# A change to a kernel

A Trainium2 kernel in Tile. Each change is traced through the code before it is run; then its result is given, and at the end why.

## The inputs

From the reference program:

~~~python
D_MODEL = 1024
BATCH = 1
SEQ = 1024
DEPTH = 1
DEC_BATCH = 8
DEC_SEQ = 4
PAST_LEN = 512
PAGE_SIZE = 128
HEAD_DIM = 64
ATT_GROUPS = ((128, 1), (512, 4), (2048, 16))
HEADS_PER_GROUP = 4
N_ATT_HEADS = HEADS_PER_GROUP * len(ATT_GROUPS)
ATT_WIDTH = N_ATT_HEADS * HEAD_DIM
SSM_HEAD_DIM = 64
SSM_WIDTH = D_MODEL
SSM_HEADS = SSM_WIDTH // SSM_HEAD_DIM
SSM_STATE = 128
SSM_GROUPS = 2
SSM_HPG = SSM_HEADS // SSM_GROUPS
SSM_CONV = 4
SSM_CHUNK = 128
XBC_WIDTH = SSM_WIDTH + 2 * SSM_GROUPS * SSM_STATE
MIX_WIDTH = ATT_WIDTH + SSM_WIDTH
IN_SPLITS = (ATT_WIDTH, 2 * ATT_WIDTH, 3 * ATT_WIDTH, 3 * ATT_WIDTH + SSM_WIDTH, 3 * ATT_WIDTH + SSM_WIDTH + XBC_WIDTH)
IN_WIDTH = IN_SPLITS[-1] + SSM_HEADS
D_FF = 128 * int(math.ceil(8 * D_MODEL / 3 / 128))
FFN_CONV = 3
EPS = 1e-6
kernel_name = 'hymba_ssd_dilated_convffn_step'
~~~

The reference program's inputs, by name, type and shape:

~~~text
x_prompt: float32 [1, 1024, 1024]
x_sample: float32 [8, 4, 1024]
cache_kv0: float32 [1, 8, 128, 2, 4, 64]
cache_kv1: float32 [1, 8, 512, 2, 4, 64]
cache_kv2: float32 [1, 8, 512, 2, 4, 64]
state_ssm: float32 [1, 8, 16, 64, 128]
state_conv: float32 [1, 8, 3, 1536]
state_ffn_conv: float32 [1, 8, 2, 5632]
norm_mix: float32 [1, 1024]
w_in: float32 [1, 1024, 4880]
q_norm: float32 [1, 64]
k_norm: float32 [1, 64]
conv_w: float32 [1, 4, 1536]
conv_b: float32 [1, 1536]
dt_bias: float32 [1, 16]
a_log: float32 [1, 16]
d_skip: float32 [1, 16]
ssm_norm: float32 [1, 1024]
w_out: float32 [1, 1792, 1024]
norm_ffn: float32 [1, 1024]
w_up: float32 [1, 1024, 5632]
ffn_conv_w: float32 [1, 3, 5632]
ffn_conv_b: float32 [1, 5632]
w_down: float32 [1, 2816, 1024]
~~~

## The kernel

This version passes the check below. Parts that the changes do not touch are left out, as marked.

~~~python
import random
from collections import deque
from contextlib import ExitStack
from functools import partial
import numpy as np
import concourse.bass as bass
import concourse.tile as tile
from concourse import mybir
F32 = mybir.dt.float32
F32R = mybir.dt.float32r
AF = mybir.ActivationFunctionType
ALU = mybir.AluOpType
AX = mybir.AxisListType
PSUM = bass.MemoryType.PSUM
DRAM = bass.MemoryType.DRAM
D = 1024
S = 1024
NB = 8
NS = 32
NT = S + NS
HD = 64
# ... lines 22 to 29 left out
CH = 352
K8 = 8
WIN = 4880
QN = 256 + 16
# ... lines 34 to 85 left out
OUTS = [
    ("y_prompt", (1, S, D)),
    ("y_sample", (NB, 4, D)),
    ("kv0p", (1, 1, 128, 2, 4, HD)),
    ("kv1p", (1, 1, 512, 2, 4, HD)),
    ("kv2p", (1, 1, S, 2, 4, HD)),
# ... lines 92 to 94 left out
    ("kv0s", (1, NB, 4, 2, 4, HD)),
    ("kv1s", (1, NB, 4, 2, 4, HD)),
    ("kv2s", (1, NB, 4, 2, 4, HD)),
# ... lines 98 to 103 left out
def raw_ap(base, offset, dims):
    return bass.AP(tensor=base.tensor, offset=base.offset + offset, ap=dims)
RAW = (F32, F32R)
BUFFERS = {
    "ident": ([128, 128], F32, 1, 0, 9), "ones": ([128, 128], F32, 1, 0, 9), "neghalf": ([128, 24], F32, 1, 0, 9),
    "rb": ([128, NT], F32, 1, 2, 9), "rtok": ([128, 9], F32, 1, 0, 9), "ss": ([128, 9], F32, 1, 0, 9),
    "rr": ([128, 9], F32, 1, 6, 9), "cw": ([128, 260], F32, 1, 0, 9),
    "triu": ([128, 128], F32, 1, 0, 6), "par": ([16, 128], F32, 1, 0, 2), "pk": ([128, 256], F32, 1, 0, 7),
    "dt": ([128, 9, 16], F32, 1, 0, 7), "acum": ([128, 8, 16], F32, 1, 0, 6), "dend": ([128, 8, 16], F32, 1, 0, 6),
    "cdec": ([128, 8, 16], F32, 1, 0, 6), "acs": ([32, 16], F32, 1, 0, 7), "dtw": ([96, 16], F32, 1, 0, 7),
    "e128": ([128, 16], F32, 1, 0, 7), "cdecs": ([128, 8, 8], F32, 1, 0, 7), "dsk": ([128, 8], F32, 1, 0, 7),
    "dsk2": ([128, 16], F32, 1, 0, 1), "rT": ([9, 128], F32, 1, 0, 9),
# ... lines 116 to 133 stand in the diff
    "smt": ([16, 136], F32, 1, 2, 3), "ats": ([128, 6, NS], F32, 1, 2, 3),
    "dt_x": ([128, 9, 16], F32, 1, 1, 1), "dt_e": ([128, 9, 16], F32, 1, 1, 1), "dt_s": ([128, 9, 16], F32, 1, 1, 1),
    "dt_q": ([128, 9, 16], F32, 1, 1, 1), "dt_p": ([128, 9, 16], F32, 1, 1, 1), "na": ([128, 16], F32, 1, 1, 1),
    "acT": ([16, 128], F32, 1, 1, 1), "acTT": ([16, 512], F32, 2, 1, 1),
    "wl": ([128, D], RAW, 3, 2, 9), "wh": ([128, D], F32R, 2, 2, 9),
    "XS": ([128, K8, NT], RAW, 1, 3, 8), "zsm": ([128, K8, NS], F32, 1, 5, 7), "ssq": ([128, NT], F32, 1, 5, 9),
    "BC": ([128, 4, S], F32, 1, 3, 5), "BCs": ([128, 4, NS], F32, 1, 3, 7), "xss": ([128, K8, NS], F32, 1, 3, 7), "stc": ([128, 12, 24], F32, 1, 2, 4), "ncv": ([128, 12, 27], F32, 1, 3, 5),
# ... lines 141 to 150 left out
    "yh": ([128, K8, NT], F32R, 1, 7, 8), "yacc": ([128, K8, NT], F32, 1, 7, 9),
    "A0h": ([128, NT], F32R, 3, 6, 7), "A0l": ([128, NT], RAW, 3, 6, 7),
    "A1h": ([128, NT], F32R, 3, 7, 7), "A1l": ([128, NT], RAW, 3, 6, 7),
    "sqs": ([128, 8, 32], F32, 1, 7, 7),
    "x2h": ([128, K8, NT], F32R, 1, 8, 9), "x2l": ([128, K8, NT], F32R, 1, 8, 9),
    "sq2": ([128, NT], F32, 1, 8, 8), "tt": ([128, CH], F32, 2, 8, 8),
    "gp": ([128, K8, NT], F32R, 1, 9, 9), "stf": ([128, 44, 16], F32, 1, 8, 9), "st_in2": ([16, 512], F32, 1, 8, 8),
    "dl": ([128, D], RAW, 4, 9, 9), "dh": ([128, D], F32R, 4, 9, 9), "fci": ([128, 1080], F32, 2, 9, 9),
    "facc": ([128, 1080], F32, 3, 9, 9), "nf": ([128, 18], F32, 8, 9, 9), "tst": ([18, 512], F32, 1, 9, 9),
}
class Memory:
    def __init__(self, nc, base, end):
# ... lines 163 to 176 stand in the diff
            for i in range(n):
                views = [nc.alloc_sbuf_tensor_at(f"{name}_{i}_{v}", shape, d, offset=at[name, i]).ap()
                         for v, d in enumerate(dt if isinstance(dt, tuple) else (dt,))]
                ring.append(tuple(views) if isinstance(dt, tuple) else views[0])
            self.rings[name] = [ring, 0]
    @staticmethod
    def place(items, base, end):
        placed, where = [], {}
        for n, (size, name, i, t0, t1) in enumerate(items):
            at = base
            for lo, hi in sorted((o, o + z) for o, z, a, b in placed if not (b < t0 or a > t1)):
                if at + size <= lo:
                    break
                at = max(at, hi)
            if at + size > end:
                return None, n
            placed.append((at, size, t0, t1))
            where[name, i] = at
        return where, None
# ... lines 196 to 205 left out
class Side:
# ... lines 207 to 209 left out
    def add(self, name, gens, width=2, gap=1):
        ent = self.q.setdefault(name, [[], [], width, gap, 0])
        ent[0] += list(gens)
    def step(self, ent, g):
        try:
            if next(g):
                self.early.append((ent, g))
        except StopIteration:
            ent[1].remove(g)
    def pre(self):
        todo, self.early = self.early, []
        for ent, g in todo:
            self.step(ent, g)
    def tick(self):
        waits = [g for _, g in self.early]
        for ent in list(self.q.values()):
            waiting, active, width, gap, left = ent
            ent[4] = max(left - 1, 0)
            if len(active) < width and waiting and not ent[4]:
                active.append(waiting.pop(0))
                ent[4] = gap
            for g in list(active):
                if not any(g is w for w in waits):
                    self.step(ent, g)
        self.q = {n: e for n, e in self.q.items() if e[0] or e[1]}
    def drain(self, names=None):
        while set(self.q) & set(names or self.q):
            self.pre()
            self.tick()
def body(tc, A):
    nc = tc.nc
    V, AC, G, T, SP = nc.vector, nc.scalar, nc.gpsimd, nc.tensor, nc.sync
# ... lines 242 to 244 left out
    def close_all():
        for st in reversed(opened):
            st.close()
        ctx.close()
    def pool(name, side="left", space=None, **kw):
        st = ExitStack()
# ... lines 251 to 255 left out
        else:
            a["side"] = side
            a["reuse_waits"] = "tile"
        a.update(kw)
        p = st.enter_context(tc.tile_pool(**a))
        opened.append(st)
        return p, st
    R = Memory(nc, (nc.sbuf_base + 127) // 128 * 128, nc.sbuf_top // 128 * 128)
    dr, dr_st = pool("dr", space=DRAM)
    qscr = [dr.tile([S, 3, 256], F32, name=f"qscr{g}") for g in range(3)]
    qs = [[dr.tile([NS, 256], F32, name=f"qs{g}{w}") for w in range(3)] for g in range(3)]
    kcat = dr.tile([NB, 144, 2, 256], F32, name="kcat")
    oscr = [dr.tile([128, 1024], F32, name=f"oscr{g}") for g in range(3)]
    rscr = dr.tile([NT], F32, name="rscr")
    ryscr = dr.tile([NT], F32, name="ryscr")
# ... lines 271 to 276 stand in the diff
    acsscr = dr.tile([16, NS], F32, name="acsscr")
    ident = R("ident")
    SP.dma_start(ident, A["ident"])
    ones = R("ones")
    G.memset(ones, 1.0)
    neghalf = R("neghalf")
    G.memset(neghalf, -0.5)
    rb = R("rb")
    rtok = R("rtok")
    ss = R("ss")
    G.memset(ss, 1.0)
# ... lines 288 to 305 left out
    xsp = R("xsp")
    dtr = R("dtr")
    G.memset(dtr, 0.0)
    pk = R("pk")
    X = [R("xh"), R("xl")]
# ... lines 311 to 315 left out
    def p_st():
        return pp.tile([128, 512], F32, name="p_st", tag="st", bufs=3)
    side = Side()
    done = set()
    def rsqrt_mean(dst, src, n, cols):
        G.tensor_scalar(dst, src, 1.0 / n, EPS, op0=ALU.mult, op1=ALU.add)
        G.tensor_tensor(dst, dst, neghalf[: dst.shape[0], :cols], op=ALU.pow)
    def r_store(r, scr):
        ps = p_st()
        T.transpose(ps[:9, :128], r, ident)
        rT = R("rT")
# ... lines 327 to 353 stand in the diff
        xt = R("xt")
        src = A["x_prompt"][0, i * 128:(i + 1) * 128, :] if i < 8 else A["x_sample"].rearrange("b t d -> (b t) d")
        SP.dma_start(xt[:rows], src)
        xts[i] = xt
    saves = []
    def x_save():
        while saves:
            SP.dma_start(*saves.pop(0))
    def x_tile(i):
        rows = 128 if i < 8 else NS
        x_save()
        xt = xts.pop(i)
        c0 = i * 128
        jk = R("jk")
        AC.activation(jk[:rows], xt[:rows], AF.Square, accum_out=ss[:rows, i:i + 1])
        rsqrt_mean(rtok[:, i:i + 1], ss[:, i:i + 1], D, 1)
        for kk in range(2):
            ps = p_st()
            for j in range(4):
                T.transpose(ps[:, j * 128:j * 128 + rows], xt[:rows, (kk * 4 + j) * 128:(kk * 4 + j + 1) * 128],
                            ident[:rows, :rows])
            pv = ps.rearrange("p (j c) -> p j c", j=4)[:, :, :rows]
            ks = slice(kk * 4, kk * 4 + 4)
            sx = R("sx")[:, :, :rows]
            V.tensor_tensor(sx, pv, g_in[:, ks, None].to_broadcast([128, 4, rows]), op=ALU.mult)
            xr = R("xr")[:, :, :rows]
            (V.tensor_copy if kk else AC.copy)(xr, pv)
            saves.append((xscr[:, ks, c0:c0 + rows], xr))
            h = X[0][:, ks, c0:c0 + rows]
            AC.copy(h, sx)
            G.tensor_tensor(X[1][:, ks, c0:c0 + rows], sx, f32(h), op=ALU.subtract)
        if i == 8:
            for p in range(2):
                V.tensor_copy(xsp[:, :, p, :], X[p][:, :, S:NT])
# ... lines 388 to 391 left out
        ps = p_st()
        T.transpose(ps[:, :8], st_g, ident[:8, :8])
        V.tensor_copy(g_in, ps[:, :8])
    def cols_load():
# ... lines 396 to 402 left out
        st = R("cst_in")
        G.memset(st[:8, 0, :], 0.0)
        def put(b, r, ap, n):
            SP.dma_start(st[r:r + n, b, :], ap)
# ... lines 407 to 416 left out
        for _ in range(4):
            yield
        ps = p_st()
        c = 0
        for b, n in ((0, 84), (1, 128), (2, 48)):
            T.transpose(ps[:, c:c + n], st[:n, b, :], ident[:n, :n])
# ... lines 423 to 425 left out
    def states_in(sp, dst, nm, rows, per, nf):
        src = A[nm].rearrange("o b i c -> (o b i) c")
        for f0 in range(0, nf, per):
            st = R(sp)[:rows, :per * 128]
            SP.dma_start(st, src[:, f0 * 128:(f0 + per) * 128])
            yield
            ps = p_st()
            for f in range(per):
                T.transpose(ps[:, f * rows:(f + 1) * rows], st[:, f * 128:(f + 1) * 128], ident[:rows, :rows])
            yield True
            AC.copy(dst[:, f0:f0 + per, :], ps[:, :per * rows].rearrange("p (f r) -> p f r", f=per))
            yield
# ... lines 438 to 444 stand in the diff
    for w, nm in enumerate(("q_norm", "k_norm")):
# ... lines 446 to 508 stand in the diff
            d, s = stores.pop(0)
# ... lines 510 to 515 stand in the diff
        SP.dma_start(b[:, :, :n], A[f"bias{g}"])
        bias_t[g] = b
    def att_gen(g, i, at):
        qt = R("qt" + at)
        full = qscr[g].rearrange("t w c -> t (w c)")
        if g == 0:
            SP.dma_start(qt, full[i * 128:(i + 1) * 128, :])
            first = i == 0
        elif g == 1:
            r, blk = divmod(i, 2)
            SP.dma_start(qt, full[blk * 512 + r:(blk + 1) * 512:4, :])
            first = blk == 0
        else:
            for e in range(2):
                SP.dma_start(qt[e * 64:(e + 1) * 64], full[2 * i + e:S:16, :])
            first = True
# ... lines 532 to 534 left out
        ps = p_st()
# ... lines 536 to 539 left out
        qT = R("qT" + at)
# ... lines 541 to 544 left out
        nk = 128 if first else 256
        sps = p_sa()
        for h in range(4):
# ... lines 548 to 551 left out
            if not first:
# ... lines 553 to 557 left out
        P = R("P" + at)
        st = R("stt")
        off = 256 - nk if g < 2 else 0
        for h in range(4):
            hb = (h % 2) * 512 + (h // 2) * nk
            V.tensor_tensor_reduce(out=P[:, h * nk:(h + 1) * nk], in0=sps[:, hb:hb + nk],
                                   in1=bias_t[g][:, h, off:off + nk], scale=1.0, scalar=-3e38,
                                   op0=ALU.add, op1=ALU.max, accum_out=st[:, 8 + h:9 + h])
        V.tensor_scalar(st[:, 0:4], st[:, 8:12], -1.0, None, op0=ALU.mult)
        yield
        for h in range(4):
            AC.activation(P[:, h * nk:(h + 1) * nk], P[:, h * nk:(h + 1) * nk], AF.Exp, bias=st[:, h:h + 1],
                          accum_out=st[:, 4 + h:5 + h])
# ... lines 571 to 573 left out
        for b in range(nb):
# ... lines 575 to 578 left out
            pts.append(ps)
        yield True
        PT = R("PT" + at)
# ... lines 582 to 587 left out
        ps = p_st()
        for j in range(2):
            for b in range(nb):
                vt = qt if b == nb - 1 else pq
                for e in range(2):
                    h = 2 * j + e
                    T.matmul(ps[e * 64:(e + 1) * 64, j * 128:(j + 1) * 128],
                             lhsT=vt[:, 512 + h * 64:512 + (h + 1) * 64],
                             rhs=PT[:, b * 512 + h * 128:b * 512 + (h + 1) * 128],
# ... lines 597 to 603 stand in the diff
            SP.dma_start(rows[i * 128:(i + 1) * 128, :], st[:, :8])
        elif g == 1:
            AC.copy(au[:, :, blk * 512 + r:(blk + 1) * 512:4], pv)
            SP.dma_start(rows[blk * 512 + r:(blk + 1) * 512:4, :], st[:, :8])
        else:
            for e in range(2):
# ... lines 610 to 615 stand in the diff
    ml = {}
    def per_b(src):
        return raw_ap(src, 0, [[1024, NB], [0, 16], [1, 1024]])
    def samp_gen(g):
        U = U_S[g]
        q = R("sq_q")
        SP.dma_start(q, per_b(qs[g][0]))
# ... lines 623 to 625 left out
        o = R("so")
        m = R(f"ml{g}")
        ml[g] = m
        def load(w, c):
            kt = R("kt")
            if g == 0:
                SP.dma_start(kt[:, :768], raw_ap(kcat, w * 256 + c * 3 * 512, [[9 * 512, 128], [512, 3], [1, 256]]))
            elif c == U - 1:
                SP.dma_start(kt, per_b(qs[g][1 + w]))
            else:
                SP.dma_start(kt, raw_ap(A[f"cache_kv{g}"], w * 256 + c * DIL[g] * 512,
                                        [[32 * 512, 128], [512, 4], [1, 256]]))
            return kt
        order = [(w, c) for w in range(2) for c in range(3 if g == 0 else U)]
        queue = list(order)
        tiles = {}
        def ahead(n):
            while queue and len(tiles) < n:
# ... lines 644 to 646 left out
                tiles[queue.pop(0)] = load(w, c)
        ahead(1)
        yield
        for w, c in order:
# ... lines 651 to 653 left out
            kt = tiles.pop((w, c))
            ahead(1)
            if w == 1 and c == 0:
                V.tensor_tensor(sc[:, :U * 16], sc[:, :U * 16], bl[:, :U * 16], op=ALU.add)
                sv = sc[:, :U * 16].rearrange("p (u e) -> p e u", e=16)
                V.tensor_reduce(m[:, 0:16], sv, op=ALU.max, axis=AX.X, negate=True)
                V.tensor_tensor(sv, sv, m[:, 0:16, None].to_broadcast([128, 16, U]), op=ALU.add)
                AC.activation(sc[:, :U * 16], sc[:, :U * 16], AF.Exp)
                V.tensor_reduce(m[:, 16:32], sv, op=ALU.add, axis=AX.X)
                yield
            if g == 0:
                for t in range(4):
                    pr = R("pr")
                    pv = pr.rearrange("p (u h d) -> p u h d", u=3, h=4)
                    kv = kt[:, :768].rearrange("p (u h d) -> p u h d", u=3, h=4)
                    s3 = sc[:, c * 48:(c + 1) * 48].rearrange("p (u t h) -> p u t h", u=3, t=4)[:, :, t, :]
                    if w == 0:
                        G.tensor_tensor(pr.rearrange("p (u e) -> p u e", u=3),
                                        kt[:, :768].rearrange("p (u e) -> p u e", u=3),
                                        q[:, None, t * 256:(t + 1) * 256].to_broadcast([128, 3, 256]), op=ALU.mult)
                        yield
                        V.tensor_reduce(s3, pv, op=ALU.add, axis=AX.X)
                    else:
                        G.tensor_tensor(pv, kv, s3[:, :, :, None].to_broadcast([128, 3, 4, 64]), op=ALU.mult)
# ... lines 678 to 686 left out
            elif w == 0:
                G.tensor_tensor(kt, kt, q, op=ALU.mult)
                yield
                V.tensor_reduce(sc[:, c * 16:(c + 1) * 16], kt.rearrange("p (e d) -> p e d", d=64), op=ALU.add,
                                axis=AX.X)
            else:
                pb = sc[:, c * 16:(c + 1) * 16, None].to_broadcast([128, 16, 64])
                dst = o if c == 0 else kt
                G.tensor_tensor(dst.rearrange("p (e d) -> p e d", d=64), kt.rearrange("p (e d) -> p e d", d=64), pb,
                                op=ALU.mult)
                yield
                if c:
                    V.tensor_tensor(o, o, kt, op=ALU.add)
# ... lines 700 to 703 left out
    def samp_comb():
# ... lines 705 to 714 left out
        ps = p_st()
# ... lines 716 to 718 left out
        V.tensor_reduce(mt[:, 0:8], ps[:16, :128].rearrange("p (b c) -> p b c", b=8), op=ALU.min, axis=AX.X)
        V.tensor_copy(mt[:, 8:136].rearrange("p (b c) -> p b c", b=8), mt[:, 0:8, None].to_broadcast([16, 8, 16]))
        yield
        ps = p_st()
# ... lines 723 to 731 left out
        V.tensor_reduce(nm[:, 0:16], nm[:, 80:128].rearrange("p (g e) -> p e g", g=3), op=ALU.add, axis=AX.X)
        yield
        ps = p_st()
# ... lines 735 to 738 left out
        V.tensor_tensor(wv, wv, nm[:, None, 16:32].to_broadcast([128, 3, 16]), op=ALU.mult)
        yield
        ps = p_st()
        for g in range(3):
            o = R("so")
            SP.dma_start(o, oscr[g])
            yield
            V.tensor_tensor(o.rearrange("p (e d) -> p e d", d=64), o.rearrange("p (e d) -> p e d", d=64),
                            nm[:, 32 + g * 16:48 + g * 16, None].to_broadcast([128, 16, 64]), op=ALU.mult)
            yield
            for j in range(2):
                for t in range(4):
                    c = (2 * g + j) * NS + t * 8
# ... lines 752 to 756 left out
        SP.dma_start(attscr[:, :, S:NT].rearrange("c p n -> p c n"), ats)
        yield
    def comb_gen():
# ... lines 760 to 781 left out
        for q in range(2):
            pf.append(p_st())
            for i in range(4):
                T.transpose(pf[q][:12, i * 128:(i + 1) * 128], e[:, q * 4 + i].rearrange("p g h -> p (g h)"), ident)
        yield True
        for q in range(2):
# ... lines 788 to 795 stand in the diff
        f_load(1)
        f_load(2)
# ... lines 798 to 808 stand in the diff
    def dt_gen():
        def tmp(name):
            return R(name)
        x, e, s, q, p = (tmp(f"dt_{n}") for n in "xesqp")
        SP.dma_start(q[:, 0, :], raw_ap(A["dt_bias"], 0, [[0, 128], [1, 16]]))
        SP.dma_start(q[:, 1, :], raw_ap(A["a_log"], 0, [[0, 128], [1, 16]]))
        V.tensor_tensor(x, dtr, q[:, None, 0, :].to_broadcast([128, 9, 16]), op=ALU.add)
# ... lines 816 to 819 left out
        AC.activation(e, e, AF.Exp, scale=-1.0)
        yield
        V.tensor_scalar(s, e, 2.0, None, op0=ALU.add)
        V.reciprocal(s, s)
        yield
        V.tensor_tensor(s, s, e, op=ALU.mult)
        V.tensor_tensor(q, s, s, op=ALU.mult)
# ... lines 827 to 830 left out
        V.scalar_tensor_tensor(p, p, 1.0, s, op0=ALU.add, op1=ALU.mult)
        V.tensor_scalar(x, x, 0.0, None, op0=ALU.max)
        V.scalar_tensor_tensor(dt, p, 2.0, x, op0=ALU.mult, op1=ALU.add)
        V.scalar_tensor_tensor(e, dt, -1.0, na[:, None, :].to_broadcast([128, 9, 16]), op0=ALU.mult, op1=ALU.mult)
# ... lines 835 to 837 left out
        ps = p_st()
# ... lines 839 to 869 left out
        ps = p_st()
# ... lines 871 to 874 left out
        SP.dma_start(acsscr, at_[:, 0:NS])
        V.tensor_tensor(at_[:, 64:128].rearrange("p (c b) -> p c b", c=8),
                        at_[:, None, 32:64:4].to_broadcast([16, 8, 8]),
                        pk[:16, 234:242, None].to_broadcast([16, 8, 8]), op=ALU.mult)
        yield
        yield
        ps = p_st()
# ... lines 882 to 887 left out
    def w_load(n):
        if n >= len(wseq):
            return
        src, nk = wseq[n]
        raw, lo = R("wl")
        SP.dma_start(raw[:, :nk * 128].rearrange("p (k c) -> p k c", k=nk), src.rearrange("(k p) c -> p k c", p=128))
        wt[n] = [None, lo, raw]
    def w_split(n, part, low):
        if n >= len(wseq):
            return
        _, nk = wseq[n]
# ... lines 899 to 901 left out
        hi, lo, raw = w
        c = slice(part * nk // 2 * 128, (part + 1) * nk // 2 * 128)
        if low:
            V.tensor_tensor(lo[:, c], raw[:, c], f32(hi[:, c]), op=ALU.subtract)
        else:
            AC.copy(hi[:, c], raw[:, c])
    def fm_unit(ps, hl, moving, c0, k0, k1):
        hi, lo, _ = hl
        for k in range(k0, k1):
            mh, ml_ = moving[k]
            c = slice(k * 128, (k + 1) * 128)
            T.matmul(ps[:, :CH], lhsT=hi[:, c], rhs=mh[:, c0:c0 + CH], start=k == 0, stop=False)
            T.matmul(ps[:, :CH], lhsT=hi[:, c], rhs=ml_[:, c0:c0 + CH], start=False, stop=False)
            T.matmul(ps[:, :CH], lhsT=lo[:, c], rhs=mh[:, c0:c0 + CH], start=False, stop=k == len(moving) - 1)
# ... lines 916 to 920 left out
    def chunk(n, moving, evac, psum=p_mm, after=None, more=None, steps=(0, 2, 2, 2), hold=None, first=0):
        held = []
        pss = []
        for j in range(3 if first else 0):
            pss.append(psum())
            fm_unit(pss[j], wt[n], moving, j * CH, 0, first)
        for j in range(3):
            if j == 0:
                w_load(n + 2)
            ps = pss[j] if first else psum()
            fm_unit(ps, wt[n], moving, j * CH, first, len(moving))
            side.pre()
            if j == 0:
                run_post(steps[0])
            held.append(partial(evac, j, ps))
# ... lines 936 to 940 left out
            if hold is None or hold in done:
                while held:
                    held.pop(0)()
# ... lines 944 to 946 left out
            side.tick()
# ... lines 948 to 951 left out
        del wt[n]
    XCH = [8, 10, 0, 1, 2, 3, 9, 11, 4, 5, 6, 7]
    win = A["w_in"][0]
    for f in XCH:
        wseq.append((win[:, 3328 + f * 128:3328 + (f + 1) * 128], 8))
    for f in range(8):
        wseq.append((win[:, 2304 + f * 128:2304 + (f + 1) * 128], 8))
    for m in range(8):
        wseq.append((A["w_out"][0, 0:768, m * 128:(m + 1) * 128], 6))
    for m in range(8):
        wseq.append((A["w_out"][0, 768:1792, m * 128:(m + 1) * 128], 8))
    PART = 2
    NP = 22 // PART
    for f in range(22):
        for u in range(2):
# ... lines 967 to 972 stand in the diff
        else:
            bias_load(2, "2")
            side.add("att", att_chain(2, "2"), 4, 2)
        side.add("kvout", [kv_out(g)], 1)
    def kv_out(g):
        keep = (128, 512, S)[g]
        dst = A[f"kv{g}p"].rearrange("a b s w h d -> (a b s) w (h d)")
        for r in range(0, keep, 128):
            for _ in range(3):
                yield
            SP.dma_start(dst[r:r + 128], qscr[g][S - keep + r:S - keep + r + 128, 1:3, :])
    def samp_rows(g, w):
        SP.dma_start(A[f"kv{g}s"].rearrange("a b t w h d -> (a b t) w (h d)")[:, w - 1, :], qs[g][w])
        if g == 0:
            ck = A["cache_kv0"].rearrange("a b r w h d -> (a b) r w (h d)")[:, :, w - 1]
            SP.dma_start(kcat[:, 0:128, w - 1], ck)
            SP.dma_start(kcat[:, 132:144, w - 1], ck[:, 0:12])
            SP.dma_start(kcat[:, 128:132, w - 1], qs[0][w].rearrange("(b t) c -> b t c", b=NB))
# ... lines 991 to 1001 stand in the diff
                if n + 2 < 9:
                    x_tile(ORDER[n + 2])
# ... lines 1004 to 1015 stand in the diff
                if n in (1, 3):
                    w_load(n // 2)
                if n in (5, 6):
                    w_split(0, n - 5, False)
# ... lines 1020 to 1034 stand in the diff
    XS, YL = R("XS")
    zsm = R("zsm")
    ssq = R("ssq")
    BC = R("BC")
    xss, BCs = R("xss"), R("BCs")
    SP.dma_start(rb, raw_ap(rscr, 0, [[0, 128], [1, NT]]))
    ncv = R("ncv")
    group_end(2)
    Xm = [(X[0][:, k], X[1][:, k]) for k in range(K8)]
    SEG = 7
    def xbc_chunk(n, f):
        ci = R(f"ci{n % 2}")
        smp = ci[:, 1027:1083].rearrange("p (b s) -> p b s", s=SEG)
        def evac(j, ps):
            c0 = j * CH
            if j == 0:
                G.memset(ci[:, 0:3], 0.0)
                G.tensor_copy(smp[:, :, 0:3], stc[:, f, :].rearrange("p (b s) -> p b s", s=3))
            w = min(CH, S - c0)
            V.tensor_tensor(ci[:, 3 + c0:3 + c0 + w], ps[:, :w], rb[:, c0:c0 + w], op=ALU.mult)
            if j == 2:
                V.tensor_tensor(smp[:, :, 3:7], ps[:, w:w + NS].rearrange("p (b t) -> p b t", t=4),
                                rb[:, S:NT].rearrange("p (b t) -> p b t", t=4), op=ALU.mult)
        def after():
            acc = R("acc")
            L = 1080
            def first():
                AC.activation(acc[:, :L], ci[:, 0:L], AF.Identity, scale=cw_x[:, 0, f:f + 1], bias=cb_x[:, f:f + 1])
                G.tensor_copy(ncv[:, f, :].rearrange("p (j s) -> p j s", s=3),
# ... lines 1064 to 1067 left out
            def last():
                dst, smp = (XS[:, f], xss[:, f]) if f < 8 else (BC[:, f - 8], BCs[:, f - 8])
                AC.activation(dst[:, :S], acc[:, :S], AF.Silu)
# ... lines 1071 to 1073 left out
            before = list(post) or [int, int]
            post.clear()
            return [before[0], first, before[1]] + [partial(tap, i) for i in (1, 2, 3)] + [last]
        chunk(n, Xm, evac, after=after, steps=(1, 1, 2, 1))
# ... lines 1078 to 1080 left out
    def ab_load():
        if ab_order:
            g, c = ab_order.pop(0)
# ... lines 1084 to 1086 left out
    def ssd_gen(g, c):
# ... lines 1088 to 1099 left out
        V.tensor_tensor(xdt.rearrange("p (h d) -> p h d", h=8), ps1.rearrange("p (h d) -> p h d", h=8),
                        dt[:, c, g * 8:g * 8 + 8, None].to_broadcast([128, 8, 64]), op=ALU.mult)
# ... lines 1102 to 1105 left out
        Ab = decays.pop((g, c))
# ... lines 1107 to 1114 left out
        G.tensor_tensor(xdw.rearrange("p (h d) -> p h d", h=8), xdt.rearrange("p (h d) -> p h d", h=8),
                        dend[:, c, g * 8:g * 8 + 8, None].to_broadcast([128, 8, 64]), op=ALU.mult)
        yield
        V.tensor_tensor(M, M, cbm[:, None, :128].to_broadcast([128, 8, 128]), op=ALU.mult)
        G.tensor_tensor(Ab, Ab, Ct[:, None, :].to_broadcast([128, 8, 128]), op=ALU.mult)
        yield
        hp = hst.get(g)
        ps = p_sa()
# ... lines 1123 to 1133 left out
        T.matmul(pss, lhsT=cbm[:, 128:256], rhs=xdw, start=True, stop=True)
        hn = R("hn")
        if hp is not None:
            G.tensor_tensor(hn.rearrange("p (h d) -> p h d", h=8), hp.rearrange("p (h d) -> p h d", h=8),
                            cdec[:, c, g * 8:g * 8 + 8, None].to_broadcast([128, 8, 64]), op=ALU.mult)
# ... lines 1139 to 1164 left out
    def ssd_go(g):
        side.add("ssd", [ssd_gen(g, c) for c in range(8)], 5, 2)
        if g:
            side.q["ssd"][3] = 1
        yield
    def comb_go():
        while "att" in side.q and (side.q["att"][0] or side.q["att"][1]):
# ... lines 1172 to 1174 left out
    side.add("comb", [comb_go()], 1)
    for g in range(2):
        need = {("x", f) for f in ((8, 10, 0, 1, 2, 3), (9, 11, 4, 5, 6, 7))[g]}
        side.add(f"ssd_go{g}", [when(need | {"att"}, partial(ssd_go, g))], 1)
    for n, f in enumerate(XCH):
# ... lines 1180 to 1194 left out
    side.add("conv_out", [when({"att", ("x", 7)}, conv_out)], 1)
    def samp_ssd():
# ... lines 1197 to 1199 left out
        SP.dma_start(Ab, raw_ap(acsscr, 0, [[0, 32], [NS, 16], [1, NS]]))
        h8 = lambda ap: ap.rearrange("p (h d) -> p h d", d=64)
        x3 = R("hT")[:, :, :96]
        V.tensor_copy(x3.rearrange("p f (r n) -> p f r n", r=3), xss[:, :, None, :].to_broadcast([128, 8, 3, NS]))
        b3 = R("b3")
        V.tensor_copy(b3.rearrange("p g (r n) -> p g r n", r=3), BCs[:, 0:2, None, :].to_broadcast([128, 2, 3, NS]))
        yield
        px = []
        for g in range(2):
# ... lines 1209 to 1211 left out
            px.append(ps)
# ... lines 1213 to 1219 left out
        for g in range(2):
            hs = slice(g * 8, g * 8 + 8)
            c = slice(g * 512, (g + 1) * 512)
            V.tensor_tensor(h8(xdt[:, c]), h8(px[g][:32]), dt[:32, 8, hs, None].to_broadcast([32, 8, 64]), op=ALU.mult)
            V.tensor_tensor(h8(xw[:, c]), h8(px[g][:96]), dtw[:, hs, None].to_broadcast([96, 8, 64]), op=ALU.mult)
        cbm = R("scbm")
        V.tensor_tensor(cbm, pb[:32, 0:64].rearrange("p (g i) -> p g i", g=2),
                        pk[:32, None, 0:32].to_broadcast([32, 2, 32]), op=ALU.mult)
# ... lines 1228 to 1236 left out
        V.tensor_tensor(M, Ab, acs[:, :, None].to_broadcast([32, 16, 32]), op=ALU.subtract)
        V.tensor_scalar(M, M, 0.0, None, op0=ALU.min)
# ... lines 1239 to 1243 left out
        for g in range(2):
            V.tensor_tensor(M[:, g * 8:g * 8 + 8], M[:, g * 8:g * 8 + 8],
                            cbm[:, None, g, :].to_broadcast([32, 8, 32]), op=ALU.mult)
        ys = R("ys")
        V.tensor_tensor(ys, xss, dsk[:, :, None].to_broadcast([128, 8, NS]), op=ALU.mult)
# ... lines 1249 to 1265 left out
        def state(c):
            g = c // 4
            st = sts.pop(c)
            if c % 4 == 0:
                Bms[g] = R("Bm")
                V.tensor_tensor(Bms[g], f32(Bt[:, g, None, :]).to_broadcast([96, 8, 128]),
                                pk[:96, 226:234, None].to_broadcast([96, 8, 128]), op=ALU.mult)
            pt = []
            for q in range(2):
                pt.append(p_st())
                for j in range(4):
                    T.transpose(pt[q][:, j * 128:(j + 1) * 128], st[:, q * 4 + j, :], ident)
# ... lines 1278 to 1281 left out
            G.tensor_tensor(st, st, cdecs[:, c, :, None].to_broadcast([128, 8, 128]), op=ALU.mult)
# ... lines 1283 to 1290 left out
            for q in range(2):
                pn.append(p_st())
# ... lines 1293 to 1296 left out
            V.tensor_tensor(mk.rearrange("p q (e d) -> p q e d", e=2),
                            ps[:, :256].rearrange("p (q e d) -> p q e d", q=2, e=2),
                            em[:, :, 2 * c:2 * c + 2, None].to_broadcast([128, 2, 2, 64]), op=ALU.mult)
            for q in range(2):
                sv = st[:, q * 4:q * 4 + 4, :].rearrange("p b n -> p (b n)")
                V.tensor_tensor(sv, sv, pn[q], op=ALU.add)
            SP.dma_start(raw_ap(A["ssm_s"], c * 128 * 128, [[128, 128], [16 * 64 * 128, NB], [1, 128]]), st)
# ... lines 1304 to 1309 left out
            if c == 7:
                samp_y.append(ys)
                done.add("ssd_s")
        side.add("ssdc", [state(c) for c in range(8)], 3, 2)
# ... lines 1314 to 1329 left out
    def z_chunk(n, f):
# ... lines 1331 to 1334 left out
        def evac(j, ps):
            c0 = j * CH
# ... lines 1337 to 1343 left out
        chunk(n, Xm, evac, after=after)
# ... lines 1345 to 1349 left out
        h, (raw, lo) = AT[c]
        AC.copy(h, raw)
    def at_low(c):
        h, (raw, lo) = AT[c]
# ... lines 1354 to 1369 left out
    side.drain({"ssd", "yg", "conv_out", "at", "kvout"})
# ... lines 1371 to 1376 left out
        ps = p_st()
# ... lines 1378 to 1397 left out
    def yg_samp():
# ... lines 1399 to 1401 left out
        V.tensor_tensor(ys, ys, zsm, op=ALU.mult)
        sq = R("sqs")
# ... lines 1404 to 1425 left out
    side.drain()
# ... lines 1427 to 1430 left out
    for m in range(8):
# ... lines 1432 to 1439 left out
        def after_s():
            def square(m=m):
                dst = ssq if m == 0 else R("sq2")
# ... lines 1443 to 1448 left out
    side.drain()
# ... lines 1450 to 1462 left out
    def d_load(f):
        if f < 22:
            raw, lo = R("dl")
            SP.dma_start(raw, A["w_down"][0, f * 128:(f + 1) * 128, :])
            dn[f] = [None, lo, raw]
    def d_split(f):
        if f < 22:
            hi = R("dh")
# ... lines 1471 to 1476 left out
    def up_chunk(n, f, u, more):
# ... lines 1478 to 1480 left out
        def evac(j, ps):
            c0 = j * CH
# ... lines 1483 to 1490 left out
        def after():
            acc = R("facc")
            L = 1072
            def first():
# ... lines 1495 to 1523 left out
    def tails_out(p):
        f0 = p * PART
        ps = p_tr()
# ... lines 1527 to 1529 left out
        st = R("tst")
        AC.copy(st, ps[:18])
        for u in range(2):
            c = u * FF + f0 * 128
            src = st[:, u * 256:(u + 1) * 256]
# ... lines 1535 to 1537 left out
    def out_half(i, q):
# ... lines 1539 to 1542 left out
        ps = p_tr()
# ... lines 1544 to 1546 left out
        dst = A["y_prompt"][0, i * 128:(i + 1) * 128, :] if i < 8 else A["y_sample"].rearrange("b t d -> (b t) d")
        c = slice(q * 512, (q + 1) * 512)
        SP.dma_start(dst[:, c], ot[:n, c])
    def down(p, last=False):
# ... lines 1551 to 1555 left out
        for n, (m, j) in enumerate(units):
            c = slice(j * CH, (j + 1) * CH)
            ps = p_dn()
            for x, f in enumerate(fs):
                hi, lo, _ = dn[f]
# ... lines 1561 to 1604 left out
def kernel(**inputs):
# ... lines 1606 to 1611 left out
    for n, a in given.items():
        arrays[f"in_{n}_dram"] = a
        A[n] = nc.dram_tensor(f"in_{n}_dram", a.shape, mybir.dt.from_np(a.dtype), kind="ExternalInput").ap()
    for i, (n, shape) in enumerate(OUTS):
        A[n] = nc.dram_tensor(f"out_{i}_dram", shape, F32, kind="ExternalOutput").ap()
# ... lines 1617 to 1620 left out
~~~

## The check

Each version is built for the chip and then run in the instruction-level simulator with its race detector on. The run must end, and the outputs must be finite and agree with the reference within bounds. A version can fail by a data race, a semaphore race, a deadlock, NaN or inf, wrong values, a read of memory that it has not written, or a refusal by the build. The simulator fills memory that was never written with NaN and refuses most reads of bytes that still belong to an earlier tile. Tile gives a tile its slot at its first write; tiles of one tag take their slots in the order in which the code first writes them, while other ready work may be reordered; a deadlock over slots is found when the kernel is built.

## Change 1, to the kernel above

~~~diff
--- before.py
+++ after.py
@@ -116,18 +116,19 @@
     "xsp": ([128, K8, 2, NS], F32R, 1, 0, 2), "dtr": ([128, 9, 16], F32, 1, 0, 2), "qg": ([128, 2, 256], F32, 1, 0, 2),
     "xh": ([128, K8, NT], F32R, 1, 0, 6), "xl": ([128, K8, NT], F32R, 1, 0, 6),
     "xt": ([128, D], F32, 4, 0, 0), "jk": ([128, D], F32, 1, 0, 0), "sx": ([128, 4, 128], F32, 2, 0, 0), "xr": ([128, 4, 128], F32, 4, 0, 0), "cst_in": ([128, 3, 128], F32, 1, 1, 1), "cst_g": ([8, 128], F32, 1, 0, 0),
-    "wql0": ([128, 4, QN], RAW, 2, 0, 2), "wqh0": ([128, 4, QN], F32R, 2, 0, 2),
-    "wql1": ([128, 4, QN], RAW, 2, 0, 1), "wqh1": ([128, 4, QN], F32R, 2, 0, 1),
-    "sb": ([128, QN], F32, 4, 0, 2), "sq": ([128, 256], F32, 3, 0, 2), "sm": ([128, 4], F32, 4, 0, 2),
-    "qo": ([128, 256], F32, 3, 0, 2),
-    "AU": ([128, 6, S], F32, 1, 1, 3.5), "stt": ([128, 12], F32, 5, 1, 3),
+    "wqkl": ([128, 4, 512], RAW, 2, 0, 1.5), "wqkh": ([128, 4, 512], F32R, 2, 0, 1.5),
+    "wvl": ([128, 4, QN], RAW, 2, 0, 2), "wvh": ([128, 4, QN], F32R, 2, 0, 2),
+    "sb": ([128, 512], F32, 3, 0, 2), "sq": ([128, 512], F32, 2, 0, 2), "sm": ([128, 8], F32, 4, 0, 2),
+    "qo": ([128, 512], F32, 2, 0, 2),
+    "AU0": ([128, 2, S], F32, 1, 1, 2), "AU1": ([128, 2, S], F32, 1, 1.5, 3), "AU2": ([128, 2, S], F32, 1, 3, 3.5),
+    "ac": ([128, S], F32, 4, 3.5, 3.5), "stt": ([128, 12], F32, 5, 1, 3),
     "bias": ([128, 4, 256], F32, 1, 1, 2), "qt": ([128, 768], F32, 4, 1, 2), "qT": ([128, 512], F32, 3, 1, 2),
     "P": ([128, 1024], F32, 2, 1, 2), "PT": ([128, 1024], F32, 1, 1, 2),
     "bias2": ([128, 4, 128], F32, 1, 3, 3), "qt2": ([128, 768], F32, 3, 3, 3), "qT2": ([128, 512], F32, 2, 3, 3),
     "P2": ([128, 512], F32, 2, 3, 3), "PT2": ([128, 512], F32, 1, 3, 3),
     "cs": ([128, 8, 3, 8], F32, 1, 3.5, 3.5), "mn": ([128, 8, 4], F32, 1, 3.5, 3.5), "ce": ([128, 8, 3, 4], F32, 1, 3.5, 3.5),
     "cwt": ([128, 8, 3, 4], F32, 1, 3.5, 3.5), "fT": ([12, S], F32, 1, 3.5, 3.5), "F": ([128, S], F32, 3, 3.5, 3.5),
-    "sq_q": ([128, 1024], F32, 1, 1, 2), "so": ([128, 1024], F32, 1, 1, 3), "kt": ([128, 1024], F32, 3, 1, 2),
+    "sq_q": ([128, 1024], F32, 1, 1, 2), "so": ([128, 1024], F32, 1, 1, 3), "kt": ([128, 1024], F32, 2, 1, 2),
     "pr": ([128, 768], F32, 2, 1, 2), "bl": ([128, 144], F32, 1, 1, 2), "sc": ([128, 144], F32, 1, 1, 2),
     "ml0": ([128, 32], F32, 1, 1, 3), "ml1": ([128, 32], F32, 1, 1, 3), "ml2": ([128, 32], F32, 1, 1, 3),
     "snm": ([128, 128], F32, 1, 2, 3), "b16": ([128, 128], F32, 1, 2, 3), "bsel": ([128, 8], F32, 1, 2, 3),
@@ -163,14 +164,15 @@
         items = sorted(((self.size((shape,)), name, i, t0, t1)
                         for name, (shape, _, n, t0, t1) in BUFFERS.items() for i in range(n)),
                        key=lambda x: (-x[0], x[1], x[2]))
-        rnd = random.Random(1)
-        for _ in range(20000):
-            at, bad = self.place(items, base, end)
+        for n in range(80000):
+            if n % 8000 == 0:
+                rnd, order = random.Random(n // 8000), list(items)
+            at, bad = self.place(order, base, end)
             if bad is None:
                 break
-            items.insert(rnd.randrange(bad), items.pop(bad))
+            order.insert(rnd.randrange(bad), order.pop(bad))
         else:
-            raise ValueError(f"no room for {items[bad]}")
+            raise ValueError(f"no room for {order[bad]}")
         self.rings = {}
         for name, (shape, dt, n, _, _) in BUFFERS.items():
             ring = []
@@ -271,6 +273,7 @@
     r2scr = dr.tile([NT], F32, name="r2scr")
     xscr = dr.tile([128, K8, NT], F32, name="xscr")
     attscr = dr.tile([6, 128, NT], F32, name="attscr")
+    attraw = dr.tile([4, 128, S], F32, name="attraw")
     stat = [dr.tile([S, 8], F32, name=f"stat{g}") for g in range(3)]
     fscr = dr.tile([NH, S], F32, name="fscr")
     acscr = dr.tile([16, S], F32, name="acscr")
@@ -327,27 +330,37 @@
         AC.copy(rT, ps[:9, :128])
         SP.dma_start(scr[0:S].rearrange("(i p) -> i p", p=128), rT[:8])
         SP.dma_start(scr[S:NT].rearrange("(o p) -> o p", o=1), rT[8:9, :NS])
-    AU = R("AU")
-    col0 = [w * 768 + g * 256 for g in range(3) for w in range(3)]
-    def wq_load(sl):
+    def wq_load(kind, g):
         out = []
-        n = QN if sl == 2 else 256
         for hf in range(2):
-            raw, lo = R(f"wql{sl % 2}")
+            raw, lo = R("wqkl" if kind == "qk" else "wvl")
             src = A["w_in"][0, hf * 512:(hf + 1) * 512, :].rearrange("(k p) c -> p k c", p=128)
-            SP.dma_start(raw[:, :, :256], src[:, :, col0[sl]:col0[sl] + 256])
-            if sl == 2:
-                SP.dma_start(raw[:, :, 256:QN], src[:, :, WIN - 16:WIN])
-            out.append([None, lo, n, raw, sl % 2])
+            if kind == "qk":
+                for w in range(2):
+                    c0 = w * 768 + g * 256
+                    SP.dma_start(raw[:, :, w * 256:(w + 1) * 256], src[:, :, c0:c0 + 256])
+                n = 512
+            else:
+                c0 = 1536 + g * 256
+                SP.dma_start(raw[:, :, :256], src[:, :, c0:c0 + 256])
+                n = 256
+                if g == 0:
+                    n = QN
+                    SP.dma_start(raw[:, :, 256:QN], src[:, :, WIN - 16:WIN])
+            out.append([None, lo, n, raw])
         return out
-    def wq_split(w, hf, kks):
-        _, lo, n, raw, odd = w[hf]
+    def wq_split(w, hf, kks, kind):
+        _, lo, n, raw = w[hf]
         if w[hf][0] is None:
-            w[hf][0] = R(f"wqh{odd}")
+            w[hf][0] = R("wqkh" if kind == "qk" else "wvh")
         hi = w[hf][0]
         c = slice(kks[0], kks[-1] + 1)
         AC.copy(hi[:, c, :n], raw[:, c, :n])
         V.tensor_tensor(lo[:, c, :n], raw[:, c, :n], f32(hi[:, c, :n]), op=ALU.subtract)
+    def pieces(kind):
+        if kind == "qk":
+            return [(hf, (k,)) for hf in range(2) for k in range(4)]
+        return [(hf, (k, k + 1)) for hf in range(2) for k in (0, 2)]
     xts = {}
     def x_load(i):
         rows = 128 if i < 8 else NS
@@ -438,7 +451,7 @@
     ORDER = [8, 0, 1, 2, 3, 4, 5, 6, 7]
     gain_load()
     x_load(ORDER[0])
-    W = {0: wq_load(0)}
+    W = {("qk", 0): wq_load("qk", 0)}
     for i in ORDER[1:4]:
         x_load(i)
     qg = R("qg")
@@ -446,63 +459,69 @@
         SP.dma_start(qg[:, w, :].rearrange("p (h d) -> p h d", h=4), raw_ap(A[nm], 0, [[0, 128], [0, 4], [1, 64]]))
     gain_cols()
     x_tile(ORDER[0])
-    for hf in range(2):
-        for kk in (0, 2):
-            wq_split(W[0], hf, (kk, kk + 1))
-    x_tile(ORDER[1])
+    for hf, kks in pieces("qk"):
+        wq_split(W["qk", 0], hf, kks, "qk")
+        if (hf, kks) == (0, (3,)):
+            x_tile(ORDER[1])
     V.tensor_scalar(qg[:, 0, :], qg[:, 0, :], 0.125, None, op0=ALU.mult)
     stores, norms = [], []
-    def qkv_unit(sl, i):
-        g, w = divmod(sl, 3)
-        n = QN if sl == 2 else 256
+    def qkv_unit(kind, g, i):
+        w = W[kind, g]
+        n = w[0][2]
         ps = p_mm()
         c0 = i * 128
-        rows = 128
-        if i < 8:
-            for k in range(K8):
-                hi, lo, _, _, _ = W[sl][k // 4]
-                kk = k % 4
-                T.matmul(ps[:, :n], lhsT=X[0][:, k, c0:c0 + 128], rhs=hi[:, kk, :n], start=k == 0, stop=False)
-                T.matmul(ps[:, :n], lhsT=X[0][:, k, c0:c0 + 128], rhs=lo[:, kk, :n], start=False, stop=False)
-                T.matmul(ps[:, :n], lhsT=X[1][:, k, c0:c0 + 128], rhs=hi[:, kk, :n], start=False, stop=k == K8 - 1)
-            side.pre()
-            src = ps[:, :n]
-        else:
-            rows = NS
-            for k in range(K8):
-                hi, lo, _, _, _ = W[sl][k // 4]
-                kk = k % 4
-                st = xsp[:, k].rearrange("p a c -> p (a c)")
-                T.matmul(ps[:64, :n], lhsT=st, rhs=hi[:, kk, :n], start=k == 0, stop=False)
-                T.matmul(ps[:64, :n], lhsT=st, rhs=lo[:, kk, :n], start=False, stop=k == K8 - 1)
-            side.pre()
-            t = R("sb")
+        rows = 128 if i < 8 else NS
+        for hf in range(2):
+            hi, lo = w[hf][:2]
+            for kk in range(4):
+                k = hf * 4 + kk
+                first, last = k == 0, k == K8 - 1
+                if i < 8:
+                    xh, xl = X[0][:, k, c0:c0 + 128], X[1][:, k, c0:c0 + 128]
+                    T.matmul(ps[:, :n], lhsT=xh, rhs=hi[:, kk, :n], start=first, stop=False)
+                    T.matmul(ps[:, :n], lhsT=xh, rhs=lo[:, kk, :n], start=False, stop=False)
+                    T.matmul(ps[:, :n], lhsT=xl, rhs=hi[:, kk, :n], start=False, stop=last)
+                else:
+                    st = xsp[:, k].rearrange("p a c -> p (a c)")
+                    T.matmul(ps[:64, :n], lhsT=st, rhs=hi[:, kk, :n], start=first, stop=False)
+                    T.matmul(ps[:64, :n], lhsT=st, rhs=lo[:, kk, :n], start=False, stop=last)
+            if hf == 0 and kind == "qk" and i < 8:
+                side.pre()
+                side.tick()
+        side.pre()
+        src = ps[:, :n]
+        if i == 8:
+            t = R("sq")
             AC.copy(t[:NS, :n], ps[32:64, :n])
             V.tensor_tensor(t[:NS, :n], ps[:NS, :n], t[:NS, :n], op=ALU.add)
             src = t[:NS, :n]
+        m = 512 if kind == "qk" else 256
         sb = R("sb")
-        AC.activation(sb[:rows, :256], src[:, :256], AF.Copy, scale=rtok[:rows, i:i + 1])
-        if sl == 2:
+        AC.activation(sb[:rows, :m], src[:, :m], AF.Copy, scale=rtok[:rows, i:i + 1])
+        if n == QN:
             AC.activation(dtr[:rows, i, :], src[:, 256:QN], AF.Copy, scale=rtok[:rows, i:i + 1])
-        if w < 2:
+        if kind == "qk":
             sq = R("sq")
-            AC.activation(sq[:rows], sb[:rows, :256], AF.Square)
+            AC.activation(sq[:rows], sb[:rows], AF.Square)
         while norms:
             norms.pop(0)()
-        dst = qscr[g][c0:c0 + 128, w, :] if i < 8 else qs[g][w]
-        if w == 2:
-            stores.append((dst, sb[:rows, :256]))
+        if kind == "v":
+            stores.append((qscr[g][c0:c0 + 128, 2, :] if i < 8 else qs[g][2], sb[:rows, :256]))
             return
         sm = R("sm")
-        V.tensor_reduce(sm[:rows], sq[:rows].rearrange("p (h d) -> p h d", h=4), op=ALU.add, axis=AX.X)
-        rsqrt_mean(sm[:rows], sm[:rows], HD, 4)
+        V.tensor_reduce(sm[:rows], sq[:rows].rearrange("p (h d) -> p h d", h=8), op=ALU.add, axis=AX.X)
+        rsqrt_mean(sm[:rows], sm[:rows], HD, 8)
         def norm():
             o = R("qo")
-            V.tensor_tensor(sq[:rows].rearrange("p (h d) -> p h d", h=4),
-                            sb[:rows, :256].rearrange("p (h d) -> p h d", h=4),
-                            sm[:rows, :, None].to_broadcast([rows, 4, 64]), op=ALU.mult)
-            V.tensor_tensor(o[:rows], sq[:rows], qg[:rows, w, :], op=ALU.mult)
-            stores.append((dst, o[:rows]))
+            V.tensor_tensor(sq[:rows].rearrange("p (h d) -> p h d", h=8),
+                            sb[:rows].rearrange("p (h d) -> p h d", h=8),
+                            sm[:rows, :, None].to_broadcast([rows, 8, 64]), op=ALU.mult)
+            V.tensor_tensor(o[:rows], sq[:rows], qg[:rows].rearrange("p w c -> p (w c)"), op=ALU.mult)
+            if i < 8:
+                stores.append((qscr[g][c0:c0 + 128, 0:2, :].rearrange("t w c -> t (w c)"), o[:rows]))
+            else:
+                for q in range(2):
+                    stores.append((qs[g][q], o[:rows, q * 256:(q + 1) * 256]))
         norms.append(norm)
     def flush(keep=0):
         while len(stores) > keep:
@@ -510,6 +529,7 @@
             SP.dma_start(d, s)
     prev = {}
     bias_t = {}
+    AUg = {}
     def bias_load(g, at):
         n = 256 if g < 2 else 128
         b = R("bias" + at)
@@ -597,7 +617,7 @@
                              start=b == 0, stop=b == nb - 1)
         yield True
         pv = ps[:, :256].rearrange("p (j c) -> p j c", j=2)
-        au = AU[:, 2 * g:2 * g + 2, :]
+        au = AUg[g]
         rows = stat[g]
         if g == 0:
             AC.copy(au[:, :, i * 128:(i + 1) * 128], pv)
@@ -610,6 +630,9 @@
                 AC.copy(au[:, :, 2 * i + e:S:16], pv[:, :, e * 64:(e + 1) * 64])
                 SP.dma_start(rows[2 * i + e:S:16, :], st[e * 64:(e + 1) * 64, :8])
         yield
+        if g < 2 and i == 7:
+            for j in range(2):
+                SP.dma_start(attraw[2 * g + j], au[:, j, :])
     def att_chain(g, at):
         gens = [att_gen(g, i, at) for i in range(8)]
         return gens
@@ -788,8 +811,12 @@
             AC.copy(fT[:, q * 512:(q + 1) * 512], pf[q][:12])
         SP.dma_start(fscr, fT)
         Fs = {}
+        acs_ = {4: AUg[2][:, 0, :], 5: AUg[2][:, 1, :]}
         def f_load(c):
             Fs[c] = R("F")
+            if c < 4:
+                acs_[c] = R("ac")
+                SP.dma_start(acs_[c], attraw[c])
             for e2 in range(2):
                 SP.dma_start(Fs[c][e2 * 64:(e2 + 1) * 64, :], raw_ap(fscr, (2 * c + e2) * S, [[0, 64], [1, S]]))
         f_load(0)
@@ -798,11 +825,11 @@
         yield
         yield
         for c in range(6):
-            (V if c % 2 else G).tensor_tensor(AU[:, c, :], AU[:, c, :], Fs.pop(c), op=ALU.mult)
+            (V if c % 2 else G).tensor_tensor(acs_[c], acs_[c], Fs.pop(c), op=ALU.mult)
             if c % 2:
                 yield
                 for x in (c - 1, c):
-                    SP.dma_start(attscr[x, :, 0:S], AU[:, x, :])
+                    SP.dma_start(attscr[x, :, 0:S], acs_[x])
             if c < 3:
                 f_load(c + 3)
         yield
@@ -967,6 +994,7 @@
             c = u * FF + f * 128
             wseq.append((A["w_up"][0, :, c:c + 128], 8))
     def group_end(g):
+        AUg[g] = R(f"AU{g}")
         if g < 2:
             bias_load(g, "")
             side.add("att", att_chain(g, ""), 4, 2)
@@ -991,11 +1019,13 @@
         done.add(("row", g, w))
         if w == 1:
             side.add("samp", [samp_gen(g)], 1)
-    for sl in range(9):
-        g, w = divmod(sl, 3)
-        if sl + 1 < 9:
-            W[sl + 1] = wq_load(sl + 1)
+    slices = [(kind, g) for g in range(3) for kind in ("qk", "v")]
+    for sl, (kind, g) in enumerate(slices):
+        nxt = slices[sl + 1] if sl < 5 else None
+        todo = pieces(nxt[0]) if nxt else []
         for n, i in enumerate(ORDER):
+            if nxt and n == (3 if sl == 0 else 0):
+                W[nxt] = wq_load(*nxt)
             if sl == 0:
                 if n + 4 < 9:
                     x_load(ORDER[n + 4])
@@ -1004,12 +1034,13 @@
                 if n == 8:
                     x_save()
                     r_store(rtok, rscr)
-            qkv_unit(sl, i)
+            qkv_unit(kind, g, i)
             flush(1)
-            if sl + 1 < 9 and n in (2, 3, 5, 6):
-                m = (2, 3, 5, 6).index(n)
-                wq_split(W[sl + 1], m // 2, (m % 2 * 2, m % 2 * 2 + 1))
-            if sl == 8:
+            if nxt and n >= (5 if nxt[0] == "v" else 3):
+                for _ in range(1 if nxt[0] == "v" or n in (3, 4, 8) else 2):
+                    if todo:
+                        wq_split(W[nxt], *todo.pop(0), nxt[0])
+            if sl == 5:
                 if n == 0:
                     stc = R("stc")
                     side.add("states", [states_in("st_in", stc, "state_conv", 24, 4, 12)], 1)
@@ -1020,15 +1051,18 @@
                 if n in (6, 7):
                     w_split(0, n - 6, True)
             side.tick()
-            if n == 1 and sl and w == 0:
+            if n == 1 and g and kind == "qk":
                 group_end(g - 1)
-            if sl == 4 and n == 3:
+            if (kind, g) == ("qk", 1) and n == 3:
                 side.add("dt", [dt_gen()])
-            if n == 2 and w:
-                samp_rows(g, w)
+            if sl == 1 and n == 0:
+                samp_rows(0, 1)
+            if sl and n == 2:
+                samp_rows(g, 1 if kind == "qk" else 2)
+        assert not todo
         if sl == 0:
             side.add("cols", [cols_load()], 1)
-        del W[sl]
+        del W[kind, g]
     flush()
     side.add("sampc", [samp_comb()], 1)
     side.drain({"att", "dt", "samp", "states"})
~~~

### Trace

1. Hunks in order:
- BUFFERS: `wql0/wql1/...` become `wqkl/wqkh` (512 columns, ring 2, phases 0–1.5) and `wvl/wvh` (QN=272, ring 2, 0–2). `sb` goes 4→3, `sq` 3→2 and `qo` 3→2, all 512 wide; `sm` is 8 wide. `AU` splits into AU0/AU1/AU2, `ac` (ring 4) is new, `kt` goes 3→2.
- Memory search: restarts from ten seeds.
- `attraw`: a new DRAM tile [4,128,S].
- `wq_load`, `wq_split`, `pieces`: indexed by kind.
- `qkv_unit`: q and k in one 512-wide PSUM tile, with a tick inside the unit.
- `att_gen`: writes `AUg[g]`, stores to `attraw` at i==7.
- comb: reads `ac` and AU2.
- Main loop: six slices instead of nine.

2. Space. Phase 0: weights go from 8×4352=34816 to 4×8192+4×4352=50176. sb+sq+qo go from 4352+3072+3072=10496 to 6144+4096+4096=14336. That is 19200 more, in a phase without AU, kt, qt or P. Phase 1: AU 24576→8192 and kt 12288→8192 take off 20480, so the net is −1280. Phase 1.5 adds AU1 (8192) and loses dt_* (5×576), acTT (4096), acT (512) and cst_in (1536), at least 9024. Phase 2: wv equals the old wq0 bytes, +3840, AU −8192, kt −4096. Phase 3.5: AU2 8192 + ac 16384 = the old 24576. No phase with the old tenants grows past the old phase-1 load. Whether first-fit packs it cannot be formed from the printed table, since rows are left out; the sums do not forbid it.

3. Do the weight rings clobber live weights? One `wq_load` takes both slots. v0 is loaded at sl=0 n=3 into unused slots. qk1 is loaded at sl=1 n=0, after qk0's last unit (sl=0 n=8). v1 is loaded at sl=2 n=0, after v0 ended with sl=1. qk2 comes at sl=3 and v2 at sl=4, the same way. `wqkh` is taken at the first split (n=3 of a v slice), when no qk unit runs. Clear.

4. Are all pieces split? Next is v: n=5,6,7,8, one each, for four pieces. Next is qk: n=3:1, n=4:1, n=5,6,7: 2 each, for eight pieces; at n=8 `if todo` is false. `assert not todo` holds. The initial loop splits all eight before the first unit.

5. Matmul legality: 512 fp32 columns are 2048 bytes, exactly one bank, and the Trainium skill's PSUM page permits 512 output columns. The `p_mm` shape is on left-out lines; `ps[:, :CH]` slices it narrower. The group starts at k=0 and ends at k=7, in both the i<8 and the i==8 forms. The side tick inside the group uses `p_st`/`p_sa` tiles, which are other tiles and so never share its bank.

6. `sq` ring 2: can a pending norm lose its squares? sl=0: i=8 takes t=0, sq=1. Units 0..7 take 0,1,0,1,0,1,0,1. Each unit's norm runs in the next unit, after that unit wrote the other slot. sl=1 i=8: t=0 while the pending norm uses slot 1. sl=2 i=8: t=1, sq=0, no norm pending; unit 0 takes 1, and unit 7 takes 0. sl=3: t=1 against pending 0. Moreover the norm overwrites `sq` with sb×sm, so only sb and sm matter from before. Clear.

7. `sb` ring 3. qk: slot n is read by the norm during unit n+1. v: the store of unit n is issued by `flush(1)` after unit n+1. Slice change v→qk: v7 in slot s; sl=2 n=0 uses s+1, n=1 uses s+2, then the list is [v7,q8,k8] and `flush(1)` issues v7 and q8. Slot s is rewritten at n=2. It holds.

8. `qo` ring 2. o_8 is written in unit n=1; q8 is issued there and k8 after n=2, when o_0 sits in the other slot. o_1, which reuses o_8's slot, is written at n=3. Middle: o_n is issued after unit n+2 and overwritten in unit n+3. qk→v: [qk6,qk7,v8] issues two at n=0. No overwrite precedes its store.

9. DRAM rows. `samp_rows(1,1)` at sl=2 n=2 follows k8's store in the same iteration's flush. `samp_rows(0,1)` at sl=1 n=0 reads rows stored in sl=0. `samp_rows(g,2)` at n=2: v8 was issued at n=1. Does `samp_gen` load w=1 rows before `samp_rows(g,2)`? `done.add(("row", g, w))` exists, but its test would be in lines 644–646 or 651–653, which are left out and untouched. `group_end(0)` at sl=2 n=1 comes after v7's store, so `att_gen` reads stored rows.

10. `kt` ring 2: `tiles.pop`, then `ahead(1)`, gives one in use and one loaded. The use of slot a is emitted before the next trip's `ahead(1)` reloads a. The queue has width 1, so groups do not overlap. Two slots suffice.

11. Single `bias`: can `bias_load(1)` overwrite it under group 0's generators? Ticks between the two `group_end` calls: sl=2 n=2..8 gives 14, sl=3 gives 9, sl=4 n=0,1 gives 1+2, total 26 against 27 before. Generators start every 2 ticks when width 4 permits; the eighth starts near tick 15 or somewhat later, and its bias reads come a few steps on. The margin looks adequate, though some yields are left out.

12. dt buffers (phase 1,1) against AU1 (1.5). `dt_gen` is added at sl=2 n=3, and reads `dtr` completed in sl=1. AU1 is not written until well into the group-1 generators, more than 24 ticks later: 1+10+9+3=23 up to `group_end(1)`, then most of a generator. Old slack to phase 2 was 32 or so. The yields of lines 839–869 are left out; the printed ones are few.

13. AU0/AU1 to `attraw`: generator 7 starts last, and stores after its own copy and a yield; earlier generators run no more slowly unless hidden yields differ. Both j are stored for g=0,1, giving channels 0..3. `f_load(c)` reads only c<4, and channels 4,5 come from `AUg[2]`, set by `group_end(2)` before comb is added. `F` ring 3: `f_load(c+3)` follows the multiply that popped c. `ac` has four slots for four loads. The name `acs_` does not hide `acs`.

14. Operands: `sm` [rows,8,1] broadcasts over 64; `neghalf[:, :8]` is within 24; the `"t w c -> t (w c)"` view of 0:2 has w stride 256 and merges. `dtr` comes from `src[:, 256:QN]` only where n==QN, that is v0. All are sound.

15. Weighing: no printed line gives a failure. The riskiest new access is the two-slot `qo`/`sq` reuse around the doubled i=8 stores; `flush(1)` after each unit closes it. Residual risk lies in the packing search and in the dt/AU1 phase boundary. The forecast is a pass.

Verdict before the run: it passes the check (chance of passing: 80 in 100).

### Result

The version passed the check. It also gave the right result on a Trainium2 chip.

## Why change 1 passed

A near version read memory that it had not written, or went out of bounds:

~~~text
RuntimeError: Attempt to read data for sbuf tensor xr_3_0_94 (id: 43) accessed memory that's potentially conflicting with
  - kt_1_0_162 (line 180, 
~~~

From that version to this one:

~~~diff
--- before.py
+++ after.py
@@ -122,5 +122,5 @@
     "qo": ([128, 512], F32, 2, 0, 2),
     "AU0": ([128, 2, S], F32, 1, 1, 2), "AU1": ([128, 2, S], F32, 1, 1.5, 3), "AU2": ([128, 2, S], F32, 1, 3, 3.5),
-    "ac": ([128, S], F32, 3, 3.5, 3.5), "stt": ([128, 12], F32, 5, 1, 3),
+    "ac": ([128, S], F32, 4, 3.5, 3.5), "stt": ([128, 12], F32, 5, 1, 3),
     "bias": ([128, 4, 256], F32, 1, 1, 2), "qt": ([128, 768], F32, 4, 1, 2), "qT": ([128, 512], F32, 3, 1, 2),
     "P": ([128, 1024], F32, 2, 1, 2), "PT": ([128, 1024], F32, 1, 1, 2),
@@ -1056,5 +1056,7 @@
             if (kind, g) == ("qk", 1) and n == 3:
                 side.add("dt", [dt_gen()])
-            if n == 2:
+            if sl == 1 and n == 0:
+                samp_rows(0, 1)
+            if sl and n == 2:
                 samp_rows(g, 1 if kind == "qk" else 2)
         assert not todo
~~~

Every `x_tile` writes `xr`, whose lifetime is phase 0. `kt` has phases 1 to 2, so `place` may give both the same bytes. `samp_rows(g, 1)` queues `samp_gen(g)`, which loads `kt`.

In the near version `if n == 2:` also fires at sl=0. `samp_gen(0)` then runs while `x_tile(ORDER[n + 2])` is still being called, up to n=6, and while `saves` still holds stores that read `xr`. The first load takes `kt` slot 0 and the next takes slot 1. The message names `xr_3` as read and `kt_1` as the conflicting tensor: a phase-1 write came before a phase-0 read. That the refused read is a save from `x_save` is likely; the printed message gives no instruction.

This version requires `sl` for the n=2 call and adds `if sl == 1 and n == 0: samp_rows(0, 1)`. By then the last `x_tile` has run, and `x_save()` at n=8 of slice 0 has issued every save. The old kernel was protected in the same way: its k slice was sl=1, after all x tiles.

The deciding rule, that phase ranges must match emission order, comes from the code's `place`; the refusal of the read comes from the message. The `ac` ring growing from 3 to 4 can move addresses in `place`; it does not change the order of the `kt` writes and the `xr` reads.

The trace in hindsight. The forecast was right, but the trace did not reach the fragile point. Step 9 asked only whether the DRAM rows were stored before `samp_rows(0, 1)`, never whether `kt` shares bytes with `xr`. Step 15 put the risk at `qo`/`sq`.

Step 12 is false in "1+10+9+3=23": `dt_gen` is added after the n=3 tick, so the count is 10+9+3=22. AU1 is still written only later, inside a generator.

Steps 2, 5, 9, 11, 12 and 13 leaned partly on left-out lines. The pass settles for the simulator that the packing exists, that the bias and dt lifetimes hold, and that `attraw` is complete. The chip result was right as well.

To carry over. When slices of a software-pipelined loop are merged, recheck every side task triggered by slice and trip number: its first write to a hand-placed buffer must still follow the last read of each earlier-phase buffer that may share its bytes.
